# A change to a kernel

A Trainium2 kernel in raw Bass. Each change is traced through the code before it is run; then its result is given, and at the end why.

## The inputs

From the reference program:

~~~python
D_MODEL = 2048
BATCH = 1
SEQ = 256
DEPTH = 1
DN_HEADS = 16
DN_DK = 128
DN_DV = 128
DN_CONV = 4
DN_CHUNK = 64
DN_QK = DN_HEADS * DN_DK
DN_V = DN_HEADS * DN_DV
DA_HEADS = 16
DA_HEAD_DIM = 64
DA_V_DIM = 2 * DA_HEAD_DIM
DA_QK = DA_HEADS * 2 * DA_HEAD_DIM
DA_V = DA_HEADS * DA_V_DIM
Q_BLOCK = 128
D_FF = -(-8 * D_MODEL // (3 * 256)) * 256
DEEPNORM_ALPHA = (2 * DEPTH) ** 0.25
DEEPNORM_BETA = (8 * DEPTH) ** -0.25
LN_EPS = 1e-5
RMS_EPS = 1e-6
IN_SIZES = (DN_QK, DN_QK, DN_V, DN_V, DN_HEADS, DN_HEADS, DA_QK, DA_QK, DA_V, D_MODEL, D_MODEL)
D_IN = sum(IN_SIZES)
kernel_name = 'hybrid_gdn_diffattn_alibi_deepnorm'
_drawn_inputs = setup_inputs
def setup_inputs(seed: int = 0) -> dict:
    key = jax.random.key(seed)
    ks = jax.random.split(key, 16)
    f32 = jnp.float32
    bounds = _partition_bounds()
    def dense(k, shape, fan_in, gain=1.0):
        return jax.random.normal(k, shape, f32) * (gain * fan_in ** -0.5)
    col_scale = np.ones((D_IN,), np.float32)
    col_scale[bounds[2]:bounds[3]] = DEEPNORM_BETA
    col_scale[bounds[8]:bounds[9]] = DEEPNORM_BETA
    x = jax.random.normal(ks[0], (BATCH, SEQ, D_MODEL), f32)
    w_in = dense(ks[1], (DEPTH, D_MODEL, D_IN), D_MODEL) * jnp.asarray(col_scale)
    conv_w = dense(ks[2], (DEPTH, DN_CONV, 2 * DN_QK + DN_V), DN_CONV)
    a_log = jnp.log(jax.random.uniform(ks[3], (DEPTH, DN_HEADS), f32, 1.0, 16.0))
    dt = jnp.exp(jax.random.uniform(ks[4], (DEPTH, DN_HEADS), f32, math.log(1e-3), math.log(1e-1)))
    dt_bias = dt + jnp.log(-jnp.expm1(-dt))
    dn_norm_w = 1.0 + 0.02 * jax.random.normal(ks[5], (DEPTH, DN_DV), f32)
    da_lambda = 0.1 * jax.random.normal(ks[6], (DEPTH, 4, DA_HEAD_DIM), f32)
    da_norm_w = 1.0 + 0.02 * jax.random.normal(ks[7], (DEPTH, DA_V_DIM), f32)
    w_branch_a = dense(ks[8], (DEPTH, DN_V, D_MODEL), DN_V, DEEPNORM_BETA)
    w_branch_b = dense(ks[9], (DEPTH, DA_V, D_MODEL), DA_V, DEEPNORM_BETA)
    w_out = dense(ks[10], (DEPTH, D_MODEL, D_MODEL), D_MODEL, DEEPNORM_BETA)
    ln_g = 1.0 + 0.02 * jax.random.normal(ks[11], (DEPTH, 2, D_MODEL), f32)
    ln_b = 0.02 * jax.random.normal(ks[12], (DEPTH, 2, D_MODEL), f32)
    w_gate = dense(ks[13], (DEPTH, D_MODEL, D_FF), D_MODEL, DEEPNORM_BETA)
    w_up = dense(ks[14], (DEPTH, D_MODEL, D_FF), D_MODEL, DEEPNORM_BETA)
    w_down = dense(ks[15], (DEPTH, D_FF, D_MODEL), D_FF, DEEPNORM_BETA)
    return {'x': x, 'w_in': w_in, 'conv_w': conv_w, 'a_log': a_log, 'dt_bias': dt_bias,
            'dn_norm_w': dn_norm_w, 'da_lambda': da_lambda, 'da_norm_w': da_norm_w,
            'w_branch_a': w_branch_a, 'w_branch_b': w_branch_b, 'w_out': w_out,
            'ln_g': ln_g, 'ln_b': ln_b, 'w_gate': w_gate, 'w_up': w_up, 'w_down': w_down}
def setup_inputs(seed=0):
    import zlib
    import numpy as np
    out = dict(_drawn_inputs(seed))
    spreads = {}
    factors = {'a_log': 3.048, 'dn_norm_w': 8.0, 'da_lambda': 3.354, 'da_norm_w': 8.0}
    for name, (base, spread) in spreads.items():
        noise = np.random.default_rng([zlib.crc32(name.encode()), seed]).standard_normal(out[name].shape)
        drawn = base * np.exp(spread * noise) if base else spread * noise
        out[name] = __import__('jax').numpy.asarray(drawn.astype(out[name].dtype))
    for name, factor in factors.items():
        out[name] = (out[name] * factor).astype(out[name].dtype)
    return out
~~~

## The kernel

This version passes the check below. Parts that the changes do not touch are left out, as marked.

~~~python
import math
from contextlib import ExitStack
import numpy as np
import concourse.bass as bass
from concourse import mybir
F32 = mybir.dt.float32
I32 = mybir.dt.int32
F32R = mybir.dt.float32r
ALU = mybir.AluOpType
ACT = mybir.ActivationFunctionType
X = mybir.AxisListType.X
P = 128
D = 2048
SEQ = 256
TOK = SEQ // P
KC = D // P
HEADS = 16
HB = 4
NB = HEADS // HB
CH = 64
SB = 32
CONV = 4
D_FF = -(-8 * D // (3 * 256)) * 256
NG = 512
# ... lines 25 to 32 left out
CONV_LINKS, BUILD_LINKS, SCAN_LINKS, DA_LINKS = 12, 13, 7, 25
OT_SLOTS = (12, 14)
OT_TURN = {11: 3, 12: 4, 14: 2, 18: 1, 20: 3, 21: 3}
OT_HI = 29
V_TURN = {21: 1, 22: 3, 23: 3, 27: 3, 28: 2, 29: 2, 30: 1, 31: 1}
TURN = range(1, 7)
TURN_HI = 8
# ... lines 40 to 46 stand in the diff
TPG = KC // TK
RING = 4
AHEAD = 3
ALPHA = 2.0 ** 0.25
LAMBDA_INIT = 0.8 - 0.6 * math.exp(0.0)
LN_EPS = 1e-5
RMS_EPS = 1e-6
# ... lines 54 to 63 left out
CONST = {}
_at = 0
for _n, _w in [("ident", P), ("after", P), ("same", P), ("upto", CH), ("eye", CH), ("incl", CH),
               ("pairs", CH), ("level", LEVELS * CH), ("negdist", 3 * P), ("slopes", HEADS)]:
    CONST[_n] = (_at, _at + _w)
    _at += _w
NCONST = _at
PARAM = {}
_at = 0
for _n, _w in [("conv", NB * 3 * HB * CONV), ("dnw", P), ("daw", P), ("dt", HEADS), ("alog", HEADS)]:
# ... lines 74 to 80 stand in the diff
NDS = 56
def build(nc, xT, xrow, weights, w_ab, consts, early, params, lam_in, ln_in, out):
    ctx = ExitStack()
    def sb(name, shape, dt=F32):
        return ctx.enter_context(nc.sbuf_tensor(name, shape, dt))
    def sem(name):
        return ctx.enter_context(nc.semaphore(name))
    with ctx:
        act_x = sb("act_x", [P, 2, KC, SEQ], F32R)
        act_a = sb("act_a", [P, 2, KC, SEQ], F32R)
        dn = ExitStack()
        def tmp(name, shape):
            return dn.enter_context(nc.sbuf_tensor(name, shape, F32))
        cT = tmp("cT", [P, 3, HB, SEQ])
        decm = tmp("decm", [P, 8, P])
        AT = tmp("AT", [P, 8, P])
        QKT = tmp("QKT", [P, 8, P])
        TTf = tmp("TTf", [P, 8, P])
        T = tmp("T", [P, 8, CH])
        Pm = tmp("Pm", [P, 8, CH])
        Tc = tmp("Tc", [P, 8, SB])
        TTc = tmp("TTc", [P, 8, SB])
        Pc = tmp("Pc", [P, 8, SB])
        masks = tmp("masks", [P, 7, SB])
        vr = tmp("vr", [P, 2, HB, P])
        ktail = tmp("ktail", [P, HB, P])
        vn = tmp("vn", [P, 2, HB, P])
# ... lines 108 to 115 stand in the diff
        y = gates[:, 0]
        lnp = gates[:, 1]
        raw = sb("raw", [P, RING, TK, NG])
        whi = sb("whi", [P, RING, TK, NG], F32R)
        wlo = sb("wlo", [P, RING, TK, NG], F32R)
        cst = sb("cst", [P, NCONST])
# ... lines 122 to 131 stand in the diff
        g_all = sb("g_all", [P, TOK * HEADS])
        pz = sb("pz", [P, 4, TOK * HEADS])
        lnst = sb("lnst", [P, TOK, 4, 6])
        lnmv = sb("lnmv", [P, TOK, 2])
        hraw = sb("hraw", [P, TOK, NG])
        qT = sb("qT", [P, HB, SEQ])
        kT = sb("kT", [P, HB, SEQ])
        vda = sb("vda", [P, TOK, NG])
        soft = sb("soft", [P, 9 * P])
# ... lines 141 to 148 left out
        B = [ctx.enter_context(nc.psum_tensor(f"B{i}", [P, NG], F32)) for i in range(4)]
        def c(name):
            a, b = CONST[name]
            return cst[:, a:b]
# ... lines 153 to 155 left out
        ident = c("ident")
        B4 = [b[:, :].rearrange("p (h d) -> p h d", h=HB) for b in B]
# ... lines 158 to 161 left out
        def bc(ap, n):
            return ap.unsqueeze(2).broadcast_to([P, ap.shape[1], n])
        def rep(ap, m):
            return ap.unsqueeze(1).broadcast_to([P, m, ap.shape[1]])
        def d_(name):
            a, b = DS[name]
            return dsm[:, a:b]
        def by_body(ap):
            return ap.rearrange("p (j h) -> p j h", h=HB)
        def flat(ap):
            return ap.rearrange("p a b -> p (a b)")
        def units(buf):
            return buf[:, :, :, :].rearrange("p t h d -> p (t h) d")
        xt4 = [cT[:, 0], cT[:, 1], cT[:, 2], flat(units(vn)).rearrange("p (h s) -> p h s", h=HB)]
        xres = [b[:, :, :].rearrange("p h s -> p (h s)").rearrange("p (t n) -> p t n", t=TOK) for b in (qT, kT)]
# ... lines 177 to 182 stand in the diff
        vr8, vn8, od8 = units(vr), units(vn), units(od)
        zs8 = zs[:, :, :].rearrange("p t n -> p (t n)").rearrange("p (i d) -> p i d", d=P)
        def ring(r):
            return whi[:, r], wlo[:, r]
        def stay(i):
            return [flat(act_b[:, f, 4 * i:4 * i + 4, :]).rearrange("p (k n) -> p k n", k=TK) for f in range(2)]
# ... lines 189 to 195 left out
        raw_full = [sem(f"raw_full{i}") for i in range(RING)]
        hi_done = sem("hi_done")
        lo_done = sem("lo_done")
        tile_used = sem("tile_used")
        evac = [sem("evac_even"), sem("evac_odd")]
        xt_full = [sem(f"xt_full{i}") for i in range(len(XP))]
        half_full = [sem(f"half_full{i}") for i in range(HALVED)]
        ab_full = sem("ab_full")
        first_hi = sem("first_hi")
# ... lines 205 to 210 stand in the diff
        xres_used = sem("xres_used")
        out_full = sem("out_full")
# ... lines 213 to 221 stand in the diff
            dve_qkT pe_s dve_s1 dve_mx act_exp dve_pd pe_pT act_pT pe_pv act_oss dve_oh2 pe_oT2
            act_oT2 dve_oT2 dve_m pe_mT dve_turn act_mT dve_mT dve_qs pool_rs dve_ss pool_rinv dve_os pool_os pool_chain conv_chain build_chain scan_chain da_chain gain_chain""".split()
        N = {n: sem(n) for n in once + counted}
        class Chain:
            def __init__(self, eng, sm_, base=0):
                self.eng, self.sem, self.base, self.n = eng, sm_, base, 0
            def mark(self, ins):
                self.n += 1
                ins.then_inc(self.sem, 1)
                return self.base + self.n
            def until(self, count):
                self.eng.wait_ge(self.sem, count)
# ... lines 234 to 261 left out
        def _(sp):
# ... lines 263 to 275 left out
            sp.dma_start(w_first, w_ab.rearrange("p (k c) -> p k c", c=2 * HEADS)).then_inc(ab_full, 16)
# ... lines 277 to 288 left out
            sp.dma_start(vda[:, 0, 0:4 * CH], lam_in).then_inc(const_full, 16)
# ... lines 290 to 292 left out
            sp.wait_ge(N["dve_oT2"], 1 + HEADS)
# ... lines 294 to 307 left out
            at = out_m + 6
            with sp.Fori(at, total // RING) as m:
                later(m)
            sp.wait_ge(N["dve_x1"], 8)
            sp.dma_start(lnp, ln_in[1]).then_inc(ln_full, 16)
            for i in range(8):
                t, cq = divmod(i, 4)
                sp.wait_ge(N["dve_x1"], 8 + i + 1)
# ... lines 316 to 319 left out
        def _(pe):
            def mm(o, l, r, start=True, stop=True):
                return nc.tensor.matmul(o, l, r, start=start, stop=stop)
# ... lines 323 to 363 left out
            def prologue(s):
# ... lines 365 to 377 left out
                if s == 5:
                    pe.wait_ge(const_full, 48)
                    pe.wait_ge(N["act_abT"], 1)
                    pe.wait_ge(N["dve_two"], 1)
                    for t in range(TOK):
                        last = mm(B[1][:, 32 * t:32 * t + 32], oh[0:4 * HEADS, t, :], pz[0:4 * HEADS, 3, :])
                    last.then_inc(N["pe_abT"], 1)
# ... lines 385 to 391 stand in the diff
                need = {4: 4, 6: 5}
                if s in need:
                    pe.wait_ge(x_hi, need[s])
                    pe.wait_ge(x_lo, need[s])
            def turn_conv(j, kind, half):
                pe.wait_ge(evac[[0, 1, 0][kind]], 2 * j + [1, 1, 2][kind])
                pe.wait_ge(N["dve_conv"], 1 + 6 * j + 2 * kind + (0 if kind == 0 else half))
                if kind == half == 0 and not isinstance(j, int):
                    pe.wait_ge(N["act_sqq"], 1 + j)
                for i in range(2):
                    for t in range(TOK):
                        h = 2 * half + i
                        last = nc.tensor.transpose(conv_bank(kind, half)[:, i * SEQ + t * P:i * SEQ + (t + 1) * P],
                                                   hraw[:, t, h * P:(h + 1) * P], ident)
                last.then_inc(N["pe_conv"], 1)
            def dn_conv(j, s):
                for kind, slots in enumerate(CONV_SLOTS):
                    for half in range(2):
                        if s == (slots[0] if kind == 0 else slots[half]):
                            turn_conv(j, kind, half)
            def waits_end():
                pe.sem_inc(N["pe_passed"], 1)
# ... lines 414 to 432 stand in the diff
                    last.then_inc(N["pe_ktok"], 1)
                if s == 14:
                    pe.wait_ge(N["act_sqk"], 1 + 2 * j + 2)
                    pe.wait_ge(N["dve_ktail"], 1 + j + 1)
                    for t in range(TOK):
                        for h in range(HB):
                            kc = cT[:, 0, h, t * P:(t + 1) * P]
                            last = mm(B4[2 + t][:, h, :], kc, kc)
                    last.then_inc(N["pe_kk"], 1)
                if 17 <= s < 17 + 2 * ROUNDS:
                    r, odd = divmod(s - 17, 2)
                    if not odd:
                        pe.wait_ge(N["dve_t"], 1 + (ROUNDS + 1) * j + r + 1)
# ... lines 446 to 454 left out
                        last.then_inc(N["pe_p"], 1)
                    else:
                        pe.wait_ge(N["dve_p"], 1 + ROUNDS * j + r + 1)
# ... lines 458 to 467 left out
                        last.then_inc(N["pe_t"], 1)
                if s == 27:
                    pe.wait_ge(N["dve_t"], 1 + (ROUNDS + 1) * (j + 1))
                    pe.wait_ge(N["act_tt"], 1 + j + 1)
# ... lines 472 to 483 left out
                if s == 28:
                    pe.wait_ge(N["act_silu"], 1 + 3 * j + 3)
# ... lines 486 to 489 left out
            def dn_scan(j, s, alone=False):
# ... lines 491 to 496 left out
                if s == 1:
                    pe.wait_ge(N["dve_vn"], 1 + 2 * j + 1)
                    pe.wait_ge(N["dve_qk"], 1 + 2 * j + 2)
# ... lines 500 to 598 left out
            def first_up(n, g):
                pe.wait_ge(evac[0], g)
                for t in range(TOK):
                    for f in range(TPG):
                        if f % 2 == 0:
                            pe.wait_ge(N["dve_x1T"], 4 * t + f // 2 + 1)
# ... lines 605 to 618 left out
            pe.wait_ge(N["dve_oT2"], 1 + HEADS)
            g0 = 4 * NB + 2
# ... lines 621 to 626 left out
            def turn_x1(t, cq):
                i = 4 * t + cq
                pe.wait_ge(N["act_xn"], i + 1)
                if i >= 4:
                    pe.wait_ge(N["act_x1f"], i - 3)
# ... lines 632 to 634 left out
                last.then_inc(N["pe_x1T"], 1)
            for i in range(4):
                pe.wait_ge(evac[i % 2], g0 + NB + i // 2)
# ... lines 638 to 644 left out
                else:
# ... lines 646 to 648 left out
                    end.then_inc(N["pe_y"], 1)
# ... lines 650 to 656 left out
            def down(piece, n, g, tiles, buf, cnt, place):
                pe.wait_ge(N["dve_mT"], 1 + cnt - 1)
                for i in range(4):
                    pe.wait_ge(evac[i % 2], g + i // 2)
                    if piece == 2 and i == 3:
                        for t in range(TOK):
                            for q in range(tiles):
# ... lines 664 to 667 left out
                                elif q == tiles - 1:
                                    end.then_inc(N["pe_y"], 1)
# ... lines 670 to 678 left out
        def _(act):
            def copy(o, i, scale=1.0):
                return nc.scalar.activation(o, i, ACT.Copy, scale=scale)
            def split(n, s):
                if isinstance(n, int) and n + s + AHEAD >= N_TILES:
                    return
                rounds, r = divmod(s + AHEAD, RING)
                act.wait_ge(raw_full[r], (16 // RING) * n + 16 * (rounds + 1))
                act.wait_ge(tile_used, n + s)
                copy(whi[:, r], raw[:, r]).then_inc(hi_done, 1)
            def split_to(m, used, at):
                act.wait_ge(raw_full[m % RING], 16 * (m // RING + 1))
                act.wait_ge(tile_used, used)
                copy(at[0], raw[:, m % RING]).then_inc(hi_done, 1)
            def x_in(i):
                a, b = XP[i]
                act.wait_ge(xt_full[i], 16)
                copy(act_x[:, 0, a:b, :], xt(a, b)).then_inc(x_hi, 1)
            def w_in(i):
                if i < HALVED:
                    act.wait_ge(half_full[i], 16)
                    copy(whi[:, i, 0], raw[:, i, 0]).then_inc(first_hi, 1)
                    act.wait_ge(raw_full[i], 16)
                    copy(whi[:, i, 1], raw[:, i, 1]).then_inc(hi_done, 1)
                else:
                    act.wait_ge(raw_full[i], 16)
                    copy(whi[:, i], raw[:, i]).then_inc(hi_done, 1)
# ... lines 706 to 709 left out
            def prologue(s):
                if s == 0:
                    x_in(4)
                    act.wait_ge(ab_full, 16)
                    copy(w_ab2[:, :, 0:2 * HEADS], w_first).then_inc(N["act_ab2"], 1)
                if s == 5:
# ... lines 716 to 727 left out
                    last.then_inc(N["act_beta"], 1)
                    act.wait_ge(N["dve_lam"], 1)
                    nc.scalar.activation(lam[:, :], lam[:, :], ACT.Exp).then_inc(N["act_lam"], 1)
                    act.wait_ge(x_lo, len(XP))
                if s == 9:
                    act.wait_ge(N["pe_sc0"], 1)
                    for t in range(TOK):
                        for f, at in (("eg", 0), ("tail", 32)):
                            a0 = SC[f][0] + 4 * t
                            last = nc.scalar.activation(scal[:, :, a0:a0 + 4],
# ... lines 738 to 747 stand in the diff
                last.then_inc(evac[pair], 1)
            def dn_evac(n, i, j):
                act.wait_ge(tile_used, n)
                if i < 3:
                    act.wait_ge(N["pe_conv"], 1 + 6 * j + 2 * i)
                    rows_out(i % 2, lambda t: hraw[:, t, :])
# ... lines 754 to 756 left out
            def dn_conv(j, s):
                for kind, slots in enumerate(CONV_SLOTS):
                    if s in slots:
# ... lines 760 to 764 left out
                        for i in range(2):
                            h = 2 * half + i
                            last = nc.scalar.activation(cT[:, kind, h, :], conv_bank(kind, half)[:, i * SEQ:(i + 1) * SEQ], ACT.Copy,
                                                        scale=cw[:, kind, h, CONV - 1:CONV])
                        last.then_inc(N["act_tap"], 1)
                    if s == slots[1] + 1:
# ... lines 771 to 792 stand in the diff
                    for t in range(TOK):
                        for h in range(HB):
                            i = HB * t + h
                            last = nc.scalar.activation(QKT[:, i, :], B4[3 - 2 * t][:, h, :], ACT.Square,
                                                        accum_out=d_("ss")[:, i:i + 1])
                        last.then_inc(N["act_sqk"], 1)
                if s == 25:
                    act.wait_ge(N["dve_t"], 1 + (ROUNDS + 1) * j + ROUNDS)
# ... lines 801 to 806 left out
                    last.then_inc(N["act_tt"], 1)
                if s == 27:
                    act.wait_ge(N["dve_t"], 1 + (ROUNDS + 1) * (j + 1))
                    act.wait_ge(N["act_tt"], 1 + j + 1)
# ... lines 811 to 813 left out
                    copy(Pm[0:CH, HB:8, :], B8[1][0:CH, HB:8, :]).then_inc(N["act_p21"], 1)
                if s == 28:
                    act.wait_ge(N["pe_x21"], 1 + j + 1)
                    copy(TTf[0:CH, 0:HB, CH:P], B8[2][0:CH, 0:HB, :], -1.0)
                    copy(TTf[0:CH, HB:8, CH:P], B8[1][0:CH, 0:HB, :], -1.0).then_inc(N["act_x21"], 1)
            def dn_scan(j, s, alone=False):
                if s == 1:
                    act.wait_ge(N["pe_so"], 1 + 2 * j + 1)
                    copy(S[:, :, :], B4[2]).then_inc(N["act_s"], 1)
                    act.wait_ge(N["pe_so"], 1 + 2 * j + 2)
                    act.wait_ge(N["dve_od"], 1 + j)
                    copy(od[:, 0], B4[3]).then_inc(N["act_o0"], 1)
                if s == 5:
                    act.wait_ge(N["dve_o1"], 1 + j + 1)
                    nc.scalar.activation(QKT[:, :, :], od8, ACT.Square).then_inc(N["act_osq"], 1)
# ... lines 829 to 832 left out
                if alone and s - 1 in OT_SLOTS:
                    t = OT_SLOTS.index(s - 1)
                    act.wait_ge(N["pe_oT"], 1 + t + 1)
                    copy(hi(act_a, HB * j, HB, t * P, (t + 1) * P), B4[2 + t]).then_inc(N["act_oT"], 1)
                if not alone and s == OT_HI:
                    act.wait_ge(N["dve_od"], 1 + j + 1)
                    copy(hi(act_a, HB * j, HB), qT[:, :, :]).then_inc(N["act_oT"], 2)
# ... lines 840 to 866 left out
            def da_mix(j, s):
                for h, s0 in enumerate(HEAD_SLOTS):
                    if s == s0 + 1:
                        act.wait_ge(N["dve_mx"], 1 + HB * j + h + 1)
                        for r, (a, b) in enumerate([(0, P), (P, 3 * P)]):
                            for m in range(2):
                                i = 2 * r + m
                                last = nc.scalar.activation(pr[:, m, a:b], pr[:, m, a:b], ACT.Exp,
                                                            bias=sm[:, 28 + i:29 + i], accum_out=sm[:, 32 + i:33 + i])
                        last.then_inc(N["act_exp"], 1)
                for h, s0 in enumerate(HEAD_SLOTS):
# ... lines 878 to 883 left out
                    if s == s0 + 4:
                        act.wait_ge(N["pe_pT"], 1 + HB * j + h + 1)
                        act.wait_ge(N["pe_pv"], 1 + HB * j + h)
                        copy(pT[:, :], B[0][:, 0:3 * P]).then_inc(N["act_pT"], 1)
                    if s == OT2_SLOTS[h]:
                        act.wait_ge(N["pe_oT2"], 1 + HB * j + h + 1)
                        copy(hi(act_b, HB * j + h, 1), B[0][:, 0:SEQ].unsqueeze(1)).then_inc(N["act_oT2"], 1)
# ... lines 891 to 898 left out
            def gates_late(s):
                if 24 <= s < 30:
# ... lines 901 to 905 left out
                    nc.scalar.activation(g, g, ACT.Sigmoid).then_inc(N["act_sig"], 1)
            body(N_GB, gb_evac, [lambda s: da_mix(NB - 1, s), gates_late])
            def turn_rows(n, place):
                buf, k = place
                act.wait_ge(N["pe_mT"], 1 + n + 1)
                for t in range(TOK):
                    copy(hi(buf, k, 4, t * P, (t + 1) * P), B4[t]).then_inc(N["act_mT"], 1)
            def split_turned(n, place):
                act.wait_ge(N["dve_turn"], 1 + n + 1)
                copy(hi(*place, 4), turned).then_inc(N["act_mT"], 2)
# ... lines 916 to 923 left out
            def normalize(i, t, cq):
                act.wait_ge(N["act_var"], TOK * i + t + 1)
                yv = y[:, t, cq * NG:(cq + 1) * NG]
                nc.scalar.activation(yv, yv, ACT.Identity, bias=sm[:, 60 + t:61 + t], scale=sm[:, 58 + t:59 + t]
                                     ).then_inc(N["act_xn"], 1)
            def gain_x1(t, cq):
                i = 4 * t + cq
                act.wait_ge(N["pe_x1T"], i + 1)
                if i == 0:
                    act.wait_ge(N["dve_lnT"], 1)
                if i >= 4:
                    act.wait_ge(N["dve_x1T"], i - 3)
                for q in range(4):
                    k = 4 * cq + q
                    last = nc.scalar.activation(xf[i % 4][:, q, :], B4[i % 4][:, q, :], ACT.Identity,
                                                bias=lnT[:, KC + k:KC + k + 1], scale=lnT[:, k:k + 1])
                last.then_inc(N["act_x1f"], 1)
            def round_x1(t, cq):
                i = 4 * t + cq
                act.wait_ge(N["act_x1f"], i + 1)
                copy(act_a[:, 0, 4 * cq:4 * cq + 4, t * P:(t + 1) * P], xf[i % 4]).then_inc(N["act_x1T"], 1)
# ... lines 945 to 980 left out
            def up(n, g, cnt, place, cq=None):
                first = isinstance(n, int) and n == N_FFN
                for s in range(TPG - 1 if first else 0, 2 * TPG):
# ... lines 984 to 987 left out
                    if s == TPG - 1:
                        act.wait_ge(tile_used, n + TPG)
                        act.wait_ge(N["dve_m"], 1 + cnt)
                        if first:
                            act.wait_ge(N["dve_x1T"], 8)
# ... lines 993 to 1008 left out
            for t in range(TOK):
                act.wait_ge(N["dve_var"], t + 1)
                nc.scalar.activation(sm[:, 58 + t:59 + t], sm[:, 56 + t:57 + t], ACT.Sqrt).then_inc(N["act_root"], 1)
        @block.gpsimd
        def _(pool):
# ... lines 1014 to 1016 left out
            ch = Chain(pool, N["pool_chain"], 1)
# ... lines 1018 to 1027 left out
            for j in range(NB + 1):
                if j > 0:
                    pool.wait_ge(N["dve_qs"], 1 + j)
                    root(d_("rs"), d_("qs")).then_inc(N["pool_rs"], 1)
                if j < NB:
                    pool.wait_ge(N["dve_ss"], 1 + j + 1)
                    ch(root(d_("rk"), d_("ss")))
                    G.tensor_tensor(d_("rinv"), d_("rk"), d_("ss"), ALU.mult).then_inc(N["pool_rinv"], 1)
# ... lines 1036 to 1039 left out
        def _(dve):
            V = nc.vector
            def tt(o, a, b, op):
                return V.tensor_tensor(o, a, b, op)
            def ts(o, a, s1, op0, s2=None, op1=None):
                if op1 is None:
                    return V.tensor_scalar(o, a, s1, None, op0)
                return V.tensor_scalar(o, a, s1, s2, op0, op1)
            def stt(o, a, s, b, op0, op1):
                return V.scalar_tensor_tensor(out=o, in0=a, scalar=s, in1=b, op0=op0, op1=op1)
            def seed(o, x):
                return ts(o.bitcast(I32), x.bitcast(I32), -0.5, ALU.mult, float(0x5F3759DF), ALU.add)
            def split(n, s):
                if isinstance(n, int) and n + s + AHEAD >= N_TILES:
                    return
                r = (s + AHEAD) % RING
                dve.wait_ge(hi_done, n + s + AHEAD + 1)
                dve.wait_ge(tile_used, n + s)
                tt(wlo[:, r], raw[:, r], whi[:, r], ALU.subtract).then_inc(lo_done, 1)
            def split_to(m, used, at):
                dve.wait_ge(hi_done, m + 1)
                dve.wait_ge(tile_used, used)
                tt(at[1], raw[:, m % RING], at[0], ALU.subtract).then_inc(lo_done, 1)
            pro = Chain(dve, N["pro_chain"])
# ... lines 1064 to 1066 left out
            def x_in(i):
                a, b = XP[i]
                dve.wait_ge(x_hi, i + 1)
                tt(act_x[:, 1, a:b, :], xt(a, b), act_x[:, 0, a:b, :], ALU.subtract).then_inc(x_lo, 1)
            def w_in(i):
                if i < HALVED:
                    dve.wait_ge(first_hi, i + 1)
                    tt(wlo[:, i, 0], raw[:, i, 0], whi[:, i, 0], ALU.subtract).then_inc(first_lo, 1)
                    dve.wait_ge(hi_done, i + 1)
                    tt(wlo[:, i, 1], raw[:, i, 1], whi[:, i, 1], ALU.subtract).then_inc(lo_done, 1)
                else:
                    dve.wait_ge(hi_done, i + 1)
                    tt(wlo[:, i], raw[:, i], whi[:, i], ALU.subtract).then_inc(lo_done, 1)
# ... lines 1080 to 1083 left out
            def prologue(s):
# ... lines 1085 to 1093 left out
                if s == 11:
                    m0, e0 = CONST["pairs"][0], CONST["eye"][0]
                    for q in range(4):
                        a, f = slice(q * SB, (q + 1) * SB), q % 2 * SB
                        V.tensor_copy(masks[a, 0:6, :], cst[a, m0:m0 + 6 * CH].rearrange("p (m c) -> p m c", c=CH)
                                      [:, :, f:f + SB])
                        V.tensor_copy(masks[a, 6, :], cst[a, e0 + f:e0 + f + SB])
                if s == 4:
                    a0 = CONST["negdist"][0]
# ... lines 1103 to 1109 stand in the diff
                                    ).then_inc(N["dve_lam"], 1)
                if s == 5:
                    dve.wait_ge(const_full, 48)
                    dve.wait_ge(N["pe_abT"], 1)
                    for t in range(TOK):
                        pro(tt(pz[:, 0, t * HEADS:(t + 1) * HEADS], B[1][:, 32 * t + HEADS:32 * t + 2 * HEADS], par[:, slice(*PARAM["dt"])],
                               ALU.add))
                    stt(pz[:, 1, :], pz[:, 0, :], -1.0, pz[:, 0, :], ALU.mult, ALU.max).then_inc(N["dve_sc0"], 1)
# ... lines 1118 to 1122 left out
                    pro(tt(r2, r, r, ALU.mult))
                    pro(ts(e, r2, 2.0 / 17, ALU.mult))
                    for k in range(7, 0, -1):
                        pro(stt(e, e, 2.0 / (2 * k + 1), r2, ALU.add, ALU.mult))
                    pro(stt(e, e, 2.0, r, ALU.add, ALU.mult))
                    pro(stt(e, pz[:, 0, :], 0.0, e, ALU.max, ALU.add))
                    for t in range(TOK):
                        a = slice(t * HEADS, (t + 1) * HEADS)
# ... lines 1131 to 1157 stand in the diff
                    a0 = PARAM["conv"][0]
                    V.tensor_copy(cw[:, :, :, :].rearrange("p k h c -> p (k h c)").unsqueeze(1),
                                  par[:, a0:a0 + NB * 48].rearrange("p (j c) -> p j c", j=NB)
                                  [:, bass.ds(j, 1), :]).then_inc(N["dve_cw"], 1)
                for kind, slots in enumerate(CONV_SLOTS):
                    if s not in slots:
                        continue
# ... lines 1165 to 1181 left out
            def v_scaled(j, t):
                tt(vr[:, t], flat(kT[:, :, :]).rearrange("p (h t c) -> p t h c", h=HB, t=TOK)[:, t],
                   bc(d_("rinv")[:, HB * t:HB * (t + 1)], P), ALU.mult).then_inc(N["dve_v"], 1)
            def dn_build(j, s, ch):
# ... lines 1186 to 1189 left out
                if s == 13:
                    dve.wait_ge(N["act_sqk"], 1 + 2 * j + 1)
                    tt(ktail[:, :, :], B4[3], bc(s_("tail")[:, 0:HB], P), ALU.mult).then_inc(N["dve_ktail"], 1)
                    dve.wait_ge(N["act_sqk"], 1 + 2 * j + 2)
                    ch(ts(d_("ss"), d_("ss"), RMS_EPS, ALU.add))
                    ch(V.reciprocal(d_("e"), d_("ss")))
                    ch(tt(d_("e"), d_("e"), s_("beta"), ALU.mult))
                    seed(d_("rk"), d_("ss")).then_inc(N["dve_ss"], 1)
# ... lines 1198 to 1204 stand in the diff
                        last = tt(AT[:, 4 * t:4 * t + 4, :], B4[2 + t], AT[:, 4 * t:4 * t + 4, :], ALU.mult)
                    last.then_inc(N["dve_at"], 1)
                    dve.wait_ge(N["dve_at"], 1 + j + 1)
                    for q in range(4):
                        a = slice(q * SB, (q + 1) * SB)
                        last = tt(TTc[a], AT[a, :, a], rep(masks[:, 0, :], 8)[a], ALU.mult)
                    ch(last)
                    ch(tt(TTc[:, :, :], rep(masks[:, 6, :], 8), TTc[:, :, :], ALU.subtract))
                    V.transpose(flat(Tc[:, :, :]), flat(TTc[:, :, :])).then_inc(N["dve_t"], 1)
                if 17 <= s < 17 + 2 * ROUNDS:
                    r, odd = divmod(s - 17, 2)
                    if not odd:
                        dve.wait_ge(N["pe_p"], 1 + ROUNDS * j + r + 1)
                        if r < ROUNDS - 1:
                            tt(Pc[:, :, :], C8[1], rep(masks[:, r + 2, :], 8), ALU.mult).then_inc(N["dve_p"], 1)
                        else:
                            V.tensor_copy(Pc[:, :, :], C8[1]).then_inc(N["dve_p"], 1)
                    else:
                        dve.wait_ge(N["pe_t"], 1 + ROUNDS * j + r + 1)
                        if r < ROUNDS - 1:
                            ch(tt(TTc[:, :, :], TTc[:, :, :], C8[2], ALU.subtract))
                            V.transpose(flat(Tc[:, :, :]), flat(TTc[:, :, :])).then_inc(N["dve_t"], 1)
                        else:
                            for q in (0, 2):
                                a, b = (slice((q + o) * SB, (q + o + 1) * SB) for o in range(2))
                                ins = ts(TTf[a, :, b], C8[2][a], -1.0, ALU.mult)
# ... lines 1231 to 1237 stand in the diff
                        dve.wait_ge(N["act_silu"], 1 + 3 * j + 2)
                    for i in range(at, at + V_TURN[s]):
                        a, b = divmod(i, 4)
                        ins = V.transpose(heads_of(kT)[b * SB:(b + 1) * SB, :, :, a, :],
                                          tokens_of(cT[:, 1])[a * SB:(a + 1) * SB, :, :, b, :])
                    if i == 15:
# ... lines 1244 to 1247 left out
                if s in (28, 29):
                    t = s - 28
                    dve.wait_ge(N["pe_kq"], 1 + 2 * j + t + 1)
                    tt(QKT[:, 4 * t:4 * t + 4, :], B4[3 * t], decm[:, 4 * t:4 * t + 4, :], ALU.mult
                       ).then_inc(N["dve_qk"], 1)
# ... lines 1253 to 1257 left out
            def dn_scan(j, s, ch, alone=False):
                if s == 0:
                    v_scaled(j, 1)
                if s in (0, 3):
                    t = s // 3
                    dve.wait_ge(N["pe_z"], 1 + 2 * j + t + 1)
                    tt(vn[:, t], B4[1 + t], bc(d_("e")[:, HB * t:HB * (t + 1)], P), ALU.mult).then_inc(N["dve_vn"], 1)
                if s == 2:
                    dve.wait_ge(N["pe_ks"], 1 + j + 1)
                    eg = bc(s_("eg")[:, HB:2 * HB], P)
                    ch(tt(vn[:, 1], B4[1], eg, ALU.mult))
                    tt(vr[:, 1], vr[:, 1], vn[:, 1], ALU.subtract)
                    tt(od[:, 1], B4[0], eg, ALU.mult).then_inc(N["dve_r"], 1)
# ... lines 1271 to 1274 left out
                if s == 4:
                    dve.wait_ge(N["pe_o1"], 1 + j + 1)
                    tt(od[:, 1], od[:, 1], B4[3], ALU.add).then_inc(N["dve_o1"], 1)
                if s == 6:
# ... lines 1279 to 1285 left out
                    seed(d_("rs"), d_("qs")).then_inc(N["dve_qs"], 1)
# ... lines 1287 to 1291 left out
                if not alone and s == OT_HI + 1:
                    dve.wait_ge(N["act_oT"], 1 + 2 * j + 2)
                    tt(lo(act_a, HB * j, HB), qT[:, :, :], hi(act_a, HB * j, HB), ALU.subtract).then_inc(N["dve_oT"], 2)
                if alone and s - 1 in OT_SLOTS:
                    t = OT_SLOTS.index(s - 1)
                    dve.wait_ge(N["act_oT"], 1 + 2 * j + t + 1)
                    tt(lo(act_a, HB * j, HB, t * P, (t + 1) * P), B4[2 + t],
                       hi(act_a, HB * j, HB, t * P, (t + 1) * P), ALU.subtract).then_inc(N["dve_oT"], 1)
            def od_turns(j, s):
                if s in OT_TURN:
                    at = sum(n for k, n in OT_TURN.items() if k < s)
# ... lines 1303 to 1315 left out
            def chained(name, base, fn, j, links, slots=BODY, **more):
                ch = Chain(dve, N[name], 1 + base)
# ... lines 1318 to 1327 left out
            def da_mix(j, s, ch):
                if s == 0:
                    a0 = CONST["slopes"][0]
                    ch(V.tensor_copy(sm[:, 44:48].unsqueeze(1), cst[:, a0:a0 + HEADS].rearrange(
                        "p (j h) -> p j h", j=NB)[:, bass.ds(j, 1), :]))
                for h, s0 in enumerate(HEAD_SLOTS):
                    if s == s0:
# ... lines 1335 to 1343 left out
                        ts(sm[:, 28:32], sm[:, 24:28], -1.0, ALU.mult).then_inc(N["dve_mx"], 1)
# ... lines 1345 to 1371 left out
            def da_turns(j, s, first):
                for which, slots in enumerate(DA_TURN_FIRST if first else DA_TURN):
                    if s not in slots:
                        continue
                    at = sum(n for k, n in slots.items() if k < s)
# ... lines 1377 to 1398 left out
            def turn_blocks(cnt, s, place):
# ... lines 1400 to 1402 left out
                if s in TURN:
                    at = 3 * (s - TURN[0])
# ... lines 1405 to 1410 left out
                if s == TURN_HI + 1:
                    dve.wait_ge(N["act_mT"], 1 + 2 * cnt + 2)
                    tt(lo(*place, 4), turned, hi(*place, 4), ALU.subtract).then_inc(N["dve_mT"], 1)
# ... lines 1414 to 1432 left out
            dve.wait_ge(N["act_sig"], 6)
# ... lines 1434 to 1436 left out
            for g in range(3):
                for q in range(TPG):
# ... lines 1439 to 1445 left out
                    if s == 3:
# ... lines 1447 to 1449 left out
                        ins.then_inc(N["dve_lnT"], 1)
# ... lines 1451 to 1473 left out
            def shift(t):
                stt(sm[:, 60 + t:61 + t], lnmv[:, t, 0:1], -1.0, sm[:, 58 + t:59 + t], ALU.mult, ALU.mult
                    ).then_inc(N["act_var"], 1)
            def finish(t):
                def centre(cq):
# ... lines 1479 to 1482 left out
                ts(x, lnmv[:, t, 1:2], LN_EPS, ALU.add).then_inc(N["dve_var"], 1)
                centre(0)
                centre(1)
                dve.wait_ge(N["act_root"], t + 1)
                dve.wait_ge(N["dve_var"], t + 1)
# ... lines 1488 to 1496 left out
                for cq in range(4):
                    a = slice(cq * NG, (cq + 1) * NG)
                    stt(y[:, t, a], y[:, t, a], o, lnp[:, 1, a], ALU.mult, ALU.add).then_inc(N["dve_x1"], 1)
            def split_x1(t, cq):
                i = 4 * t + cq
                dve.wait_ge(N["act_x1T"], i + 1)
                tt(act_a[:, 1, 4 * cq:4 * cq + 4, t * P:(t + 1) * P], xf[i % 4],
                   act_a[:, 0, 4 * cq:4 * cq + 4, t * P:(t + 1) * P], ALU.subtract).then_inc(N["dve_x1T"], 1)
# ... lines 1505 to 1516 left out
            dve.wait_ge(N["pe_y"], 1)
# ... lines 1518 to 1544 left out
            def up(n, g, cnt, place, cq=None):
                first = isinstance(n, int) and n == N_FFN
                for s in range(TPG + 1 if first else 0, 2 * TPG):
# ... lines 1548 to 1550 left out
                    if cq is not None and s in GAIN:
                        t, a = GAIN.index(s), bass.ds(NG * cq, NG)
                        dve.wait_ge(ln_full, 64)
                        dve.wait_ge(N["pe_x1T"], 8)
                        tt(y[:, t, a], y[:, t, a], lnp[:, 0, a], ALU.mult).then_inc(N["gain_chain"], 1)
                        dve.wait_ge(N["gain_chain"], 1 + TOK * cq + t + 1)
                        tt(y[:, t, a], y[:, t, a], lnp[:, 1, a], ALU.add).then_inc(N["dve_x1"], 1)
# ... lines 1558 to 1566 left out
            def down_half(piece, n, g, i, tiles, cnt, place):
                for e in range(2):
# ... lines 1569 to 1573 left out
                    if piece == i == e == 0:
                        dve.wait_ge(N["dve_x1"], 8)
# ... lines 1576 to 1619 left out
def _constants():
    i = np.arange(P)
    same = (i[:, None] // CH == i[None, :] // CH)
# ... lines 1623 to 1650 left out
def kernel(**inputs):
# ... lines 1652 to 1657 left out
    at = {"q": 0, "k": qkv, "v": 2 * qkv, "z": 3 * qkv}
# ... lines 1659 to 1709 left out
~~~

## The check

Each version is built for the chip and then run in the instruction-level simulator with its race detector on. The run must end, and the outputs must be finite and agree with the reference within bounds. A version can fail by a data race, a semaphore race, a deadlock, NaN or inf, wrong values, a read of memory that it has not written, or a refusal by the build. The simulator fills memory that was never written with NaN and refuses most reads of bytes that still belong to an earlier tile.

## Change 1, to the kernel above

~~~diff
--- before.py
+++ after.py
@@ -40,7 +40,7 @@
 GAIN = (11, 13)
 XP = [(0, 2), (2, 4), (4, 8), (8, 12), (12, 16)]
 HALVED = 2
-ROWS = range(2, 6)
+DECAY = range(4, 8)
 WARM = 2
 LATE_LO = 4
 ROUNDS = 5
@@ -74,7 +74,7 @@
     PARAM[_n] = (_at, _at + _w)
     _at += _w
 NPARAM = _at
-SC = {"beta": (0, 8), "eg": (8, 16), "tail": (16, 24), "g": (24, 32), "glo": (32, 40)}
+SC = {"beta": (0, 8), "eg": (8, 16), "tail": (16, 24), "gc": (24, 32)}
 NSC = 40
 NCUR = 24
 DS = {"e": (0, 8), "rinv": (8, 16), "rk": (16, 24), "ss": (24, 32), "qs": (32, 40), "os": (40, 48), "rs": (48, 56)}
@@ -108,8 +108,6 @@
         od = tmp("od", [P, 2, HB, P])
         S = tmp("S", [P, HB, P])
         zs = tmp("zs", [P, 2, NG])
-        g_hi, g_lo = (dn.enter_context(nc.sbuf_tensor(n, [P, 8, P], F32R)) for n in ("g_hi", "g_lo"))
-        g_r = dn.enter_context(nc.sbuf_tensor("g_r", [P, TOK * HEADS], F32R))
         dn.close()
         act_b = sb("act_b", [P, 2, KC, SEQ], F32R)
         gates = sb("gates", [P, 2, TOK, D])
@@ -122,10 +120,9 @@
         par = sb("par", [P, NPARAM])
         scal = sb("scal", [P, NB, NSC])
         cur = sb("cur", [P, NCUR])
-        gcur = sb("gcur", [P, NSC - NCUR])
+        gcur = sb("gcur", [P, 8])
         cw = sb("cw", [P, 3, HB, CONV])
         sm = sb("sm", [P, 72])
-        after_r = sb("after_r", [P, P], F32R)
         dsm = sb("dsm", [P, NDS])
         half = sb("half", [P, 8])
         lam = sb("lam", [P, 2])
@@ -177,6 +174,8 @@
         w_first = flat(AT[:, :, :])[:, 0:NG].rearrange("p (k c) -> p k c", c=2 * HEADS)
         w_ab2 = act_a[:, 0, 0:4, :].rearrange("p a b -> p (a b)").rearrange("p (k c) -> p k c", c=4 * HEADS)
         warm = flat(TTf[:, :, :])
+        centre, sums = (flat(QKT[:, :, :])[:, i * P:(i + 1) * P] for i in range(2))
+        sums_out = nc.dram_tensor("sums_out", (NB, 8 * P), F32).ap()
         def xt(a, b):
             return xt4[a // 4][:, a % 4:a % 4 + b - a, :]
         xf = [b[:, t, :].rearrange("p (q s) -> p q s", q=4) for b in (hraw, vda) for t in range(TOK)]
@@ -205,6 +204,8 @@
         first_lo = sem("first_lo")
         zeros = sem("zeros")
         const_full = sem("const_full")
+        sums_kept = sem("sums_kept")
+        sums_full = sem("sums_full")
         ln_full = sem("ln_full")
         lnT_full = sem("lnT_full")
         xres_full = [sem("xres_full0"), sem("xres_full1")]
@@ -213,9 +214,9 @@
         x_hi = sem("x_hi")
         x_lo = sem("x_lo")
         once = """pe_passed pe_ab pe_abT act_ab2 dve_ab2 act_abT dve_two pe_sc0 act_pro dve_pro dve_sc0 act_tot dve_lam act_lam
-            dve_lnT dve_x1 pe_x1T act_x1f act_x1T dve_x1T pe_y act_beta act_glo act_var dve_var act_root act_sig act_xn pro_chain ln_chain""".split()
+            dve_lnT dve_x1 pe_x1T act_x1f act_x1T dve_x1T pe_y act_beta act_gc pe_gT act_gT act_var dve_var act_root act_sig act_xn pro_chain ln_chain""".split()
         counted = """pe_conv dve_conv act_silu dve_cw act_tap
-            dve_g rows pe_dt act_decay pe_ktok act_sqk dve_ktail pe_kk dve_at dve_t act_tt pe_p dve_p pe_t
+            dve_g act_decay pe_ktok act_sqk dve_ktail pe_kk dve_at dve_t act_tt pe_p dve_p pe_t
             pe_p21 act_p21 pe_x21 act_x21 dve_vT dve_v pe_kq dve_qk
             pe_z dve_vn pe_so act_s act_o0 pe_ks dve_r pe_o1 dve_o1 pe_qtok act_osq act_sqq
             dve_oh dve_od pe_oT act_oT dve_oT
@@ -385,7 +386,11 @@
                 if s == 8:
                     pe.wait_ge(N["dve_pro"], 1)
                     mm(B[3][:, 0:32], c("same"), g_all[:, :])
-                    mm(B[3][:, 32:64], c("after"), g_all[:, :]).then_inc(N["pe_sc0"], 1)
+                    mm(B[3][:, 32:64], c("after"), g_all[:, :])
+                    mm(B[3][:, 64:96], centre, g_all[:, :]).then_inc(N["pe_sc0"], 1)
+                if s == 9:
+                    pe.wait_ge(N["act_gc"], 1)
+                    nc.tensor.transpose(B[3][0:SB, P:2 * P], pz[:, 1, :], ident).then_inc(N["pe_gT"], 1)
                 if s == 12:
                     pe.wait_ge(N["act_tot"], 1)
             def x_ready(s):
@@ -414,19 +419,10 @@
             def sub(q):
                 return slice(q * SB, (q + 1) * SB)
             def dn_build(j, s):
-                if s == 12:
-                    pe.wait_ge(N["rows"], 1 + j + 1)
-                    if isinstance(j, int):
-                        pe.wait_ge(N["act_glo"], 1)
+                if s == 13:
+                    pe.wait_ge(N["act_silu"], 1 + 3 * j + 1)
                     pe.wait_ge(N["dve_conv"], 1 + 6 * j + 2)
                     pe.wait_ge(N["act_sqq"], 1 + j)
-                    for t in range(TOK):
-                        mm(B[1 + t][:, :], after_r[:, :], flat(g_hi[:, 4 * t:4 * t + 4, :]), True, False)
-                        last = mm(B[1 + t][:, :], after_r[:, :], flat(g_lo[:, 4 * t:4 * t + 4, :]), False, True)
-                    last.then_inc(N["pe_dt"], 1)
-                if s == 13:
-                    pe.wait_ge(N["act_silu"], 1 + 3 * j + 1)
-                    pe.wait_ge(N["act_decay"], 1 + j + 1)
                     for t in range(TOK):
                         for h in range(HB):
                             last = nc.tensor.transpose(B4[3 - 2 * t][:, h, :], cT[:, 0, h, t * P:(t + 1) * P], ident)
@@ -738,10 +734,24 @@
                                                         B[3][:, at + HEADS * t:at + HEADS * t + HEADS]
                                                         .rearrange("p (j h) -> p j h", h=HB), ACT.Exp)
                     last.then_inc(N["act_tot"], 1)
-                    act.wait_ge(N["dve_g"], 2)
-                    for i in range(8):
-                        last = nc.scalar.activation(g_lo[:, i, :], c("same"), ACT.Copy, scale=gcur[:, 8 + i:9 + i])
-                    last.then_inc(N["act_glo"], 1)
+                    for t in range(TOK):
+                        by_t = B[3][:, 64 + HEADS * t:64 + HEADS * (t + 1)].rearrange("p (j h) -> p j h", h=HB)
+                        a0 = SC["gc"][0] + 4 * t
+                        copy(scal[:, :, a0:a0 + 4], by_t, -1.0)
+                        last = copy(pz[:, 1, :].rearrange("p (j t h) -> p j t h", j=NB, t=TOK)[:, :, t, :], by_t)
+                    last.then_inc(N["act_gc"], 1)
+                if s == 10:
+                    act.wait_ge(N["pe_gT"], 1)
+                    copy(sums[0:SB, :], B[3][0:SB, P:2 * P]).then_inc(N["act_gT"], 1)
+                    act.wait_ge(N["act_gT"], 1)
+                    act.dma_start(sums_out.rearrange("j (i c) -> (j i) c", c=P), sums[0:SB, :]).then_inc(sums_kept, 16)
+                if s == 11:
+                    act.wait_ge(sums_kept, 16)
+                    sums_in(0)
+            def sums_in(j):
+                act.wait_ge(N["dve_qk"], 1 + 2 * j)
+                act.dma_start(flat(decm[:, :, :]), sums_out[bass.ds(j, 1)].rearrange("o c -> (o c)").partition_broadcast(P)
+                              ).then_inc(sums_full, 16)
             def rows_out(pair, dst, func=ACT.Copy, scale=1.0):
                 for t in range(TOK):
                     last = nc.scalar.activation(dst(t), pg[pair][t][:, :], func, scale=scale)
@@ -771,22 +781,18 @@
                         act.wait_ge(N["dve_conv"], 1 + 6 * j + 2 * kind + 2)
                         nc.scalar.activation(cT[:, kind], cT[:, kind], ACT.Silu).then_inc(N["act_silu"], 1)
             def dn_build(j, s):
-                if s in ROWS and not isinstance(j, int):
-                    per = 16 // len(ROWS)
-                    if s == ROWS[0]:
+                if s == 0 and not isinstance(j, int):
+                    sums_in(j)
+                if s in (DECAY if not isinstance(j, int) else (13,)):
+                    per = 8 if isinstance(j, int) else 8 // len(DECAY)
+                    at = 0 if isinstance(j, int) else per * (s - DECAY[0])
+                    if at == 0:
+                        act.wait_ge(sums_full, 16 * (j + 1))
                         act.wait_ge(N["dve_g"], 1 + j + 1)
-                        act.wait_ge(N["pe_dt"], 1 + j)
-                    for i in range(per * (s - ROWS[0]), per * (s - ROWS[0] + 1)):
-                        last = nc.scalar.activation((g_hi if i < 8 else g_lo)[:, i % 8, :], c("same"), ACT.Copy,
-                                                    scale=gcur[:, i:i + 1])
-                    if s == ROWS[-1]:
-                        last.then_inc(N["rows"], 1)
-                if s == 12:
-                    act.wait_ge(N["pe_dt"], 1 + j + 1)
-                    act.wait_ge(N["dve_qk"], 1 + 2 * j)
-                    for t in range(TOK):
-                        last = nc.scalar.activation(decm[:, 4 * t:4 * t + 4, :], B4[1 + t], ACT.Exp)
-                    last.then_inc(N["act_decay"], 1)
+                    for i in range(at, at + per):
+                        last = nc.scalar.activation(decm[:, i, :], decm[:, i, :], ACT.Exp, bias=gcur[:, i:i + 1])
+                    if at + per == 8:
+                        last.then_inc(N["act_decay"], 1)
                 if s == 13:
                     act.wait_ge(N["pe_ktok"], 1 + j + 1)
                     act.wait_ge(N["dve_oh"], 1 + 2 * j)
@@ -1103,7 +1109,7 @@
                     pro(ts(c("same"), cst[:, a0:a0 + P], -1e9, ALU.is_ge))
                     pro(tt(c("after"), c("same"), ident, ALU.subtract))
                     pro(ts(c("same"), c("after"), -1.0, ALU.mult, 1.0, ALU.add))
-                    V.tensor_copy(after_r[:, :], c("after"))
+                    pro(ts(centre, c("same"), c("same")[:, CH - 1:CH], ALU.subtract))
                     lv = vda[:, 0, 0:4 * CH].rearrange("p (a b d) -> p a b d", a=2, b=2)
                     pro(tt(vda[:, 1, 0:2 * CH].rearrange("p (a d) -> p a d", a=2), lv[:, :, 0, :], lv[:, :, 1, :], ALU.mult))
                     V.tensor_reduce(lam[:, :], vda[:, 1, 0:2 * CH].rearrange("p (a d) -> p a d", a=2), X, ALU.add
@@ -1131,27 +1137,19 @@
                         pro(stt(g_all[:, a], e[:, a], -1.0, pz[:, 3, 0:HEADS], ALU.mult, ALU.mult))
                     dve.wait_ge(N["act_lam"], 1)
                     ts(lam[:, 0:1], lam[:, 0:1], lam[:, 1:2], ALU.subtract, LAMBDA_INIT, ALU.add).then_inc(N["dve_pro"], 1)
-                    for t in range(TOK):
-                        g0, l0 = (SC[n][0] + 4 * t for n in ("g", "glo"))
-                        a = slice(t * HEADS, (t + 1) * HEADS)
-                        pro(V.tensor_copy(g_r[:, a], g_all[:, a]))
-                        V.tensor_copy(scal[:, :, g0:g0 + 4], by_body(g_r[:, a]))
-                        pro(tt(scal[:, :, l0:l0 + 4], by_body(g_all[:, a]), by_body(g_r[:, a]), ALU.subtract))
-                    g_next(0)
                 if s == 6:
                     dve.wait_ge(N["act_beta"], 1)
                     beta = scal[:, :, slice(*SC["beta"])]
                     pro(ts(beta, beta, 1.0, ALU.add))
                     pro(V.reciprocal(beta, beta))
-                if s == 9:
-                    dve.wait_ge(N["dve_g"], 2)
-                    tt(g_hi[:, :, :], rep(c("same"), 8), bc(gcur[:, 0:8], P), ALU.mult).then_inc(N["rows"], 1)
+                if s == 10:
+                    dve.wait_ge(N["act_gc"], 1)
+                    g_next(0)
                 if s == 12:
-                    dve.wait_ge(N["act_glo"], 1)
                     dve.wait_ge(N["act_tot"], 1)
             def g_next(j):
-                dve.wait_ge(N["rows"], 1 + j)
-                V.tensor_copy(gcur[:, :].unsqueeze(1), scal[:, bass.ds(j, 1), NCUR:NSC]).then_inc(N["dve_g"], 1)
+                dve.wait_ge(N["act_decay"], 1 + j)
+                V.tensor_copy(gcur[:, :].unsqueeze(1), scal[:, bass.ds(j, 1), NCUR:NCUR + 8]).then_inc(N["dve_g"], 1)
             def dn_conv(j, s):
                 if s == 4:
                     dve.wait_ge(N["act_tap"], 1 + 6 * j)
@@ -1198,7 +1196,7 @@
                 if s == 14:
                     dve.wait_ge(N["act_decay"], 1 + j + 1)
                     dve.wait_ge(N["pe_p21"], 1 + j)
-                    ch(tt(AT[:, :, :], decm[:, :, :], bc(d_("e"), P), ALU.mult))
+                    ch(stt(AT[:, :, :], decm[:, :, :], 1.0, bc(d_("e"), P), ALU.min, ALU.mult))
                 if s == 15:
                     dve.wait_ge(N["pe_kk"], 1 + j + 1)
                     for t in range(TOK):
@@ -1231,7 +1229,7 @@
                             ch(ins)
                             V.transpose(T[SB:CH, :, 0:SB], TTf[0:SB, :, SB:CH]).then_inc(N["dve_t"], 1)
                 if s == 25:
-                    ch(tt(decm[:, :, :], decm[:, :, :], rep(c("same"), 8), ALU.mult))
+                    ch(stt(decm[:, :, :], decm[:, :, :], 1.0, rep(c("same"), 8), ALU.min, ALU.mult))
                 if s in V_TURN:
                     at = sum(n for k, n in V_TURN.items() if k < s)
                     if at == 0:
~~~

### Trace

1. The diff, hunk by hunk.
- `ROWS` becomes `DECAY = range(4, 8)`; `SC` replaces "g"/"glo" with "gc" (24, 32).
- `g_hi`, `g_lo`, `g_r`, `after_r` are removed; `gcur` becomes [P, 8].
- New views: `centre` and `sums` are columns 0:128 and 128:256 of `QKT`. New DRAM tensor `sums_out` (4, 1024).
- Semaphores added: `sums_kept`, `sums_full`, `act_gc`, `pe_gT`, `act_gT`. Removed: `rows`, `pe_dt`, `act_glo`.
- PE prologue: a third matmul into `B[3][:, 64:96]`; a transpose into `B[3][0:SB, P:2 * P]`.
- PE `dn_build`: the s == 12 matmuls go, with the waits on `rows` and `act_glo`; s == 13 loses its `act_decay` wait.
- ACT prologue: copies into `scal` and `pz[:, 1, :]`, a copy to `sums`, a store to DRAM, a broadcast load into `decm`.
- ACT `dn_build`: in-place `Exp` of `decm` with bias `gcur`.
- DVE: builds `centre`; `g_next(0)` moves to s == 10; `ALU.min` with 1.0 at s == 14 and s == 25.

2. What does `centre` hold? At s == 4 the first value `M` of `c("same")` is `negdist >= -1e9`; then `after = M - ident` and `same = 1 - after`. The values of `negdist` are in left-out lines. The printed uses fix the shape: the old code formed `after.T @ (same * g)`, the sum of g over p < k <= c, which needs `after[k, p] = 1` for k > p and `same[k, c] = 1` for k <= c. The three lines agree with that when `M` is k >= p. The triangle spans all 128 tokens, since `eg` from `same.T @ g_all` and `tail` from `after.T @ g_all` cover a whole tile of P. So `centre[k, m] = [k <= m] - [k <= 63]`, and `centre.T @ g_all` gives `gc[m] = cum[m] - cum[63]`.

3. Is the layout of the round trip right? `g_all` columns are (t, head), so `by_t` is (j, h) for tile t. `pz[:, 1, :]` is rewritten as (j, t, h), 32 columns. The transpose gives 32 rows of 128 tokens, `SB = 32`. `sums_out.rearrange("j (i c) -> (j i) c")` has 32 rows, row 8j + 4t + h. `sums_in(j)` broadcasts 1024 values, so `decm[p, i, c] = gc_i[c]`. `scal` column 24 + 4t + h holds `-gc_i[p]`, and `g_next` copies columns 24:32. The exponent is `gc_i[c] - gc_i[p] = cum[c] - cum[p]`, equal to the old sum where c >= p. The indices match.

4. What happens where c < p? The old exponent there was an empty sum, so `decm` held exp(0) = 1. The new exponent is `cum[c] - cum[p]`, the sum of -g over c < k <= p. The line `stt(g_all[:, a], e[:, a], -1.0, pz[:, 3, 0:HEADS], ALU.mult, ALU.mult)` makes g minus softplus times the head's rate, so this exponent is positive and grows with p - c up to 127 tokens. Centring cancels in the difference and bounds nothing.

5. How large does it get? `a_log` is log U(1, 16) times 3.048, so the rate exp(a_log) is u^3.048: about 4680 at u = 16, 566 at u = 8, 68 at u = 4. The softplus argument is a roughly unit normal projection plus `dt_bias` between about -6.9 and -2.3. For dt = 0.01 the mean softplus is about 0.01 × e^0.5 = 0.016. With u = 8 that is about 9 per token. Float32 exp overflows above about 88.7, reached after ten tokens; at p = 127, c = 0 the exponent is near 1100. Even u = 4 gives 1.1 per token and 140 over the tile. Among 16 heads, such values are all but certain.

6. Does the clamp come in time? The write is `nc.scalar.activation(decm[:, i, :], decm[:, i, :], ACT.Exp, bias=gcur[:, i:i + 1])`, with no clamp on the input and no mask. The `ALU.min` with 1.0 sits in later DVE instructions (s == 14 into `AT`, s == 25 into `decm`). So `decm` receives exp of arguments in the hundreds or thousands, beyond float32, and holds inf from the `Exp` until s == 25. The Trainium skill, ScalarE: Activation LUTs, gives +Inf for an input of +Inf; it does not say what a large finite argument returns. The `min` would turn inf into 1.0, so the outputs could stay finite, but the inf is written to SBUF and read as an operand at s == 14 first. This happens already at j = 0, slot 13, if any of heads 0 to 3 is fast, and otherwise in a later body.

7. Do the semaphores count? `g_next` waits `act_decay >= 1 + j` and ACT waits `dve_g >= 1 + j + 1`, consistent with counted semaphores starting at 1. j = 0: `g_next(0)` needs 1, raises `dve_g` to 2; ACT needs `sums_full >= 16` and `dve_g >= 2`, with `per = 8`, `at = 0`, and raises `act_decay` to 2, the value DVE needs at s == 14. j = 1: `sums_in(1)` needs `dve_qk >= 3`, both reads of `decm` at s = 28, 29 of body 0; slots 4 to 7 give `at` 0, 2, 4, 6 with `per = 2`; `sums_full >= 32`, `dve_g >= 3`. j = 3: `dve_qk >= 7`, `sums_full >= 64`, `dve_g >= 5`. Only one load is in flight per wait on `sums_full`. The call sites of `g_next(j)` for j > 0 are left out; its wait is met once body j - 1 has run its `Exp`.

8. Is the prologue chain ordered? `centre` is written under `pro`, ahead of `dve_pro`, which PE waits for at s == 8. The copy into `pz[:, 1, :]` follows `pe_sc0`, hence `dve_pro`, hence the DVE softplus chain that used that slice. Then `act_gc` gates the transpose, `pe_gT` the copy, `act_gT` the store, and `sums_kept >= 16` the load, which is the completion wait between dependent DMAs. The transpose into bank `B[3]` waits for `act_gc`, attached to the last ACT read of that bank. PE's s == 12 wait is still `act_tot` only; whether its next write to `B[3]` is ordered after the ACT copy at s == 10 depends on left-out lines. `QKT` is next written by ACT at `dn_build` s == 13, after the `sums_kept` wait on the same queue.

9. Does PE's lost `act_decay` wait expose a bank? It protected ACT's reads of `B4[1 + t]` in the old `Exp`, which no longer reads PSUM. The waits on `dve_conv` and `act_sqq` move to s == 13 and still guard the transposes into `B4[3]` and `B4[1]`. SBUF use shrinks. The new operands are legal: fp32 matmul, ACT reading PSUM, DMA touching only SBUF and DRAM from the ACT queue.

10. Weighing. The overflow of step 6 follows from the input scales on every schedule. The `B[3]` ordering of step 8 is only an open possibility. The forecast is inf in `decm` from the unclamped `Exp`, with a pass possible only if an intermediate inf is tolerated until the `min` removes it.

Verdict before the run: it produces NaN or inf (chance of passing: 22 in 100).

### Result

The version produced NaN or inf.

~~~text
NonfiniteError: dt.float32@decm_set+128:[[1024, 128], [1, 128]]_acted has 7990 nonfinite elements, 48.76708984375%
~~~

## Trying a fix

Steps 4 to 6 found it: `decm_set+128` is unit 1, and its 7990 nonfinite elements of 16384 fit within the 8128 positions with c < p. The exponent needs its ceiling of zero before `Exp`; `Relu` on the negated exponent supplies it on the same engine.

~~~diff
--- before.py
+++ after.py
@@ -207,4 +207,5 @@
         sums_kept = sem("sums_kept")
         sums_full = sem("sums_full")
+        decay_arg = sem("decay_arg")
         ln_full = sem("ln_full")
         lnT_full = sem("lnT_full")
@@ -738,5 +739,5 @@
                         by_t = B[3][:, 64 + HEADS * t:64 + HEADS * (t + 1)].rearrange("p (j h) -> p j h", h=HB)
                         a0 = SC["gc"][0] + 4 * t
-                        copy(scal[:, :, a0:a0 + 4], by_t, -1.0)
+                        copy(scal[:, :, a0:a0 + 4], by_t)
                         last = copy(pz[:, 1, :].rearrange("p (j t h) -> p j t h", j=NB, t=TOK)[:, :, t, :], by_t)
                     last.then_inc(N["act_gc"], 1)
@@ -791,5 +792,9 @@
                         act.wait_ge(N["dve_g"], 1 + j + 1)
                     for i in range(at, at + per):
-                        last = nc.scalar.activation(decm[:, i, :], decm[:, i, :], ACT.Exp, bias=gcur[:, i:i + 1])
+                        nc.scalar.activation(decm[:, i, :], decm[:, i, :], ACT.Relu, bias=gcur[:, i:i + 1],
+                                             scale=-1.0).then_inc(decay_arg, 1)
+                    act.wait_ge(decay_arg, 8 * j + at + per)
+                    for i in range(at, at + per):
+                        last = nc.scalar.activation(decm[:, i, :], decm[:, i, :], ACT.Exp, scale=-1.0)
                     if at + per == 8:
                         last.then_inc(N["act_decay"], 1)
~~~

With `gcur` holding plus gc[p], `Relu` gives max(gc[p] - gc[c], 0), so `Exp` at scale -1.0 stays between 0 and 1 and equals the old 1 where c < p. `decay_arg` counts eight per body, and each wait covers every issued `Relu`. The remaining risks are the `B[3]` ordering, rounding when large centred sums cancel, and left-out lines that handle semaphores. These are smaller than the fault removed. Chance of passing: 79 in 100.

The patched version passed the check.

The run confirms that holding the argument at or below zero removes the nonfinite values, and no second fault showed; the patched version was not run on a chip. The patch cures the fault and keeps the change, at the price of eight `Relu` instructions a body and a wait on `decay_arg` before each group of `Exp` instructions. The count takes the integer `j` as 0, which rests on left-out lines. Both `ALU.min` clamps now have nothing to clamp.

## Why change 1 failed

The deciding rule comes from the message: a nonfinite activation result is refused by the check, so an `ALU.min` in a later instruction comes too late. The kernel before the change also applied `Exp` into `decm`, but its `after` and `same` masks made the exponent 0 for c < p.

Harm on a chip is unclear. `ALU.min` yields 1.0 for any result above 1, and the Trainium skill, ScalarE activation tables: per-element evaluation and per-set limits, sends large inputs to a saturation cubic.

The trace in hindsight. The forecast was right. Steps 4, 5 and 6 decided it, and hold on the sign, the sizes, and the clamp that follows the `Exp`. Step 6's side remark that the result for a large finite argument is not given was wrong to stop there: such an input goes to the saturation cubic named above. The result settles step 10's doubt: the nonfinite result is refused at the `Exp` itself, so a later `min` cannot save it. Step 2 inferred the triangle from uses, with `negdist` left out; the count in the message agrees with it. Steps 6 and 7 took the integer `j` to be body 0 and the `g_next(j)` call sites on trust, both left out. Step 8's `B[3]` doubt also rested on left-out lines; the patched version keeps those accesses and the simulator reported no race there.

To carry over. When a change replaces a masked sum with a difference of cumulative sums ahead of `Exp`, work out the sign and size of the argument on the masked-out side from the input scales. Check that a mask or a clamp bounds the argument before `Exp`; under this check a clamp on a nonfinite result comes too late.
